# A change to a kernel

A Trainium2 kernel in raw Bass. Each change is traced through the code before it is run; then its result is given, and at the end why.

## The inputs

From the reference program:

~~~python
D_MODEL = 1024
BATCH = 1
SEQ = 512
DEPTH = 2
N_A_LAYERS = DEPTH // 2
N_B_LAYERS = DEPTH - N_A_LAYERS
HEAD_DIM = 128
GDN_HEADS = 6
GDN_WIDTH = GDN_HEADS * HEAD_DIM
CONV_WIDTH = 4
CHUNK = 64
FOX_HEADS = 6
FOX_WIDTH = FOX_HEADS * HEAD_DIM
Q_BLOCK = 128
MEM_LEN = 256
MEM_HEADS = 4
MEM_HEAD_DIM = 64
MEM_WIDTH = MEM_HEADS * MEM_HEAD_DIM
MIX_WIDTH = GDN_WIDTH + MEM_WIDTH
A_IN_WIDTH = 4 * GDN_WIDTH + 2 * GDN_HEADS + MEM_WIDTH
B_IN_WIDTH = FOX_WIDTH + MEM_WIDTH
KV_WIDTH = 2 * FOX_WIDTH + FOX_HEADS
FFN_HIDDEN = 2816
EPS = 1e-6
NEG_INF = -1e30
kernel_name = "yoco_gdn_fox_macaron_memory"
~~~

The reference program's inputs, by name, type and shape:

~~~text
x: float32 [1, 512, 1024]
mem: float32 [1, 256, 1024]
ffn1_norm: float32 [2, 1024]
ffn1_w_gate_up: float32 [2, 1024, 5632]
ffn1_w_down: float32 [2, 2816, 1024]
mix_norm: float32 [2, 1024]
ffn2_norm: float32 [2, 1024]
ffn2_w_gate_up: float32 [2, 1024, 5632]
ffn2_w_down: float32 [2, 2816, 1024]
gdn_w_in: float32 [1, 1024, 3340]
gdn_conv: float32 [1, 4, 2304]
gdn_A_log: float32 [1, 6]
gdn_dt_bias: float32 [1, 6]
gdn_out_norm: float32 [1, 128]
fox_w_in: float32 [1, 1024, 1024]
w_out: float32 [2, 1024, 1024]
mem_norm: float32 [1024]
mem_w_kv: float32 [2, 1024, 512]
kv_norm: float32 [1024]
kv_w: float32 [1024, 1542]
kv_b_f: float32 [6]
final_norm: float32 [1024]
~~~

## The kernel

This version passes the check below. Parts that the changes do not touch are left out, as marked.

~~~python
import math
from contextlib import ExitStack
import concourse.bass as bass
from concourse import mybir
F32 = mybir.dt.float32
F32R = mybir.dt.float32r
ALU = mybir.AluOpType
ACT = mybir.ActivationFunctionType
AX_X = mybir.AxisListType.X
P = 128
D_MODEL = 1024
SEQ = 512
DEPTH = 2
HEAD = 128
HEADS = 6
WIDTH = HEADS * HEAD
CONV = 4
CHUNK = 64
MEM_LEN = 256
MEM_HEADS = 4
MEM_HEAD = 64
MEM_WIDTH = MEM_HEADS * MEM_HEAD
FFN = 2816
EPS = 1e-6
NEG_INF = -1e30
KT = D_MODEL // P
TT = SEQ // P
MT = MEM_LEN // P
NP = FFN // P
HALF = NP // 2
FULL_UNIT = KT * 2 * P
DOWN_UNIT = HALF * P
ROW_B = 32
G_FFN1, G_MIX, G_FFN2, G_KV, G_FINAL, G_MEM = 0, 2 * KT, 4 * KT, 6 * KT, 7 * KT, 8 * KT
G_OUT = 9 * KT
GAINS = 9 * KT + 1
def unit_plan(phases):
    first_unit, first_group, sizes = {}, {}, []
    group = 0
    for name in phases:
        kind = name.rstrip("0123456789")
        first_unit[name], first_group[name] = len(sizes), group
# ... lines 43 to 70 left out
def build_trunk(nc, mem, x, ffn1_norm, ffn1_gu, ffn1_down, mix_norm, ffn2_norm, ffn2_gu, ffn2_down,
# ... lines 72 to 87 left out
    with ExitStack() as ctx:
        def sem(name):
            return ctx.enter_context(nc.semaphore(name))
        base = (nc.sbuf_base + 63) // 64 * 64
        space = nc.sbuf_usable_end - base - 64
        ctx.enter_context(nc.sbuf_tensor("arena", [P, space // 4], F32))
        cursor = [base]
        def words(shape):
            n = 1
            for s in shape[1:]:
                n *= s
            return (4 * n + 31) // 32 * 32
        def place(name, shape, dtype=F32, at=None):
            where = cursor[0] if at is None else at
            t = nc.alloc_sbuf_tensor_at(name, shape, dtype, offset=where)
            if at is None:
                cursor[0] += words(shape)
            assert where + words(shape) <= nc.sbuf_usable_end
            return t
        class Region:
            def __init__(self, start, size):
                self.next, self.end = start, start + size
            def put(self, name, shape, dtype=F32):
                t = place(name, shape, dtype, at=self.next)
                self.next += words(shape)
                assert self.next <= self.end, name
                return t
# ... lines 115 to 125 left out
        mem_v = place("mem_v", [P, DEPTH, MT, MEM_WIDTH])
        pair_at = cursor[0]
        PAIR_BYTES = 8224
        gate_up = place("gate_up", [P, 2, 2, SEQ])
        cursor[0] = pair_at + PAIR_BYTES
        raw, w_hi, w_lo, slot_at = [], [], [], []
        for s in range(2):
            slot_at.append(cursor[0])
            raw.append(place(f"raw{s}", [P, FULL_UNIT]))
            w_hi.append(place(f"w_hi{s}", [P, FULL_UNIT], F32R))
            w_lo.append(place(f"w_lo{s}", [P, FULL_UNIT], F32R))
        x_at, X_BYTES = cursor[0], 2 * KT * SEQ * 4
        x_hi = place("x_hi", [P, KT, SEQ], F32R)
        x_lo = place("x_lo", [P, KT, SEQ], F32R)
        h_at, H_BYTES = cursor[0], 2 * NP * SEQ * 4
        hid_hi = place("hid_hi", [P, NP, SEQ], F32R)
        hid_lo = place("hid_lo", [P, NP, SEQ], F32R)
        start = Region(h_at, H_BYTES)
        mem_tok = start.put("mem_tok", [P, MT, D_MODEL])
        x_tok = start.put("x_tok", [P, TT, D_MODEL])
# ... lines 146 to 172 left out
        core = Region(slot_at[1], x_at - slot_at[1] + X_BYTES)
# ... lines 174 to 185 left out
        FOX_DEEP = 6
# ... lines 187 to 205 left out
        ps = ctx.enter_context(nc.psum_tensor("ps", [P, 8, SEQ], F32))
        CONSTS = 2
        MIXER_CONSTS, FOX_CONSTS = 28, 2
        releases = {"wout0": 0, "kv0": 1, "wout1": 2}
        N_REL = KT - 1
        SETS = ((4, 6), (0, 2))
        def heads_of(b):
            return ps[:, b:b + 2, :].rearrange("p b n -> p (b n)")[:, 0:WIDTH].rearrange(
                "p (h n) -> p h n", h=HEADS)
        MIX_ORDER = (*range(HEADS, KT), *range(HEADS))
        values_at = ((), (), (0, 1), (2, 3, 4, 5))
        def step_of(p, lv):
            return (p // 2) * 2 * (HEADS - 1) + 2 * (lv - 1) + p % 2
        def pair_cols(p):
            return slice(p * P, (p + 1) * P)
        def over_columns(a, n):
            return a.rearrange("p (h o) -> p h o", o=1).broadcast_to([P, a.shape[1], n])
        def over_heads(a, n=HEADS):
            return a.rearrange("p (o n) -> p o n", o=1).broadcast_to([P, n, a.shape[1]])
        mem_in, gains_in, x_in, conv_in_sem, small_in = (sem(n) for n in (
            "mem_in", "gains_in", "x_in", "conv_w_in", "small_in"))
        consts = sem("consts")
        dve_consts = sem("dve_consts")
        table_tr, tables = sem("table_tr"), sem("tables")
        raw_in = [sem(f"raw_in{s}") for s in range(2)]
        hi_ready, lo_ready = sem("hi_ready"), sem("lo_ready")
        unit_done = sem("unit_done")
        turned = sem("turned")
        evac = sem("evac")
        sq_ready, sum_zero, sum_ready = sem("sq_ready"), sem("sum_zero"), sem("sum_ready")
        sum_done = sem("sum_done")
        rms_ready, rstd_ready = sem("rms_ready"), sem("rstd_ready")
        x_hi_ready, x_ready = sem("x_hi_ready"), sem("x_ready")
        x_free = sem("x_free")
# ... lines 240 to 281 left out
        out_rows = out.rearrange("b (t p) d -> p (b t) d", p=P)
        def blocks(w):
            return w.rearrange("(k p) n -> p k n", p=P)
        ffn_gu = [blocks(w[l]) for l in range(DEPTH) for w in (ffn1_gu, ffn2_gu)]
        ffn_down = [blocks(w[l]) for l in range(DEPTH) for w in (ffn1_down, ffn2_down)]
        def slot(u0):
            return u0 % 2
        def weights_landed(u0, i=0):
            return 32 * (u0 // 2 + 1) + 32 * i
        block = ctx.enter_context(nc.Block())
        @block.sync
        def _(sp):
            def load(u0, parts, i=0):
                if u0 >= 2:
                    sp.wait_ge(lo_ready, u0 - 1 + 2 * i)
                for dst, src in parts:
                    sp.dma_start(dst, src).then_inc(raw_in[slot(u0)], 16)
            def load_cols(u0, w, col, i=0, width=2 * P):
                dst = raw[slot(u0)][:, 0:KT * width].rearrange("p (k n) -> p k n", k=KT)
                half = KT // 2
                load(u0, [(dst[:, a:a + half, :], w[:, a:a + half, bass.ds(col, width)])
                          for a in (0, half)], i)
            def load_gate_up(u0, w, n, i=0):
                dst = raw[slot(u0)][:].rearrange("p (k g n) -> p k g n", k=KT, g=2)
                load(u0, [(dst[:, :, g, :], w[:, :, bass.ds(g * FFN + n, P)]) for g in (0, 1)], i)
            def load_down(u0, w, half, n, i=0):
                dst = raw[slot(u0)][:, 0:DOWN_UNIT].rearrange("p (k n) -> p k n", k=HALF)
                cut = HALF // 2
                load(u0, [(dst[:, a:b, :], w[:, half * HALF + a:half * HALF + b, bass.ds(n, P)])
                          for a, b in ((0, cut), (cut, HALF))], i)
            for name in phases:
                kind, idx = name[:-1], int(name[-1])
                u = first_unit[name]
                if kind == "memtr":
                    sp.dma_start(mem_tok[:], mem_rows).then_inc(mem_in, 16)
                elif kind == "memkv":
                    if idx == 0:
                        sp.wait_ge(x_in, 16 * TT)
                    for n in range(2):
                        load_cols(u + n, blocks(mem_w_kv[idx]), n * MEM_WIDTH)
# ... lines 322 to 324 left out
                    with sp.Fori(0, NP // 2 - 1) as i:
                        for j in range(2):
                            load_gate_up(u + 2 + j, ffn_gu[idx], (2 * i + (2 + j)) * P, i)
                elif kind == "down":
                    with sp.Fori(0, KT) as m:
                        for half in range(2):
                            load_down(u + half, ffn_down[idx], half, m * P, m)
                elif kind == "gdnin":
                    w = blocks(gdn_w_in[0])
                    dst = raw[slot(u)][:, 0:KT * P].rearrange("p (k n) -> p k n", k=KT)
                    a_col = 4 * WIDTH
                    load(u, [(dst[:, :, 0:ROW_B], w[:, :, a_col:a_col + ROW_B]),
                             (dst[:, :, ROW_B:P], w[:, :, a_col + HEADS:a_col + HEADS + P - ROW_B])])
                    for n in range(12):
                        load_cols(u + 1 + n, w, n * 2 * P)
                    load_cols(u + 13, w, 4 * WIDTH + 2 * HEADS)
                elif kind == "foxin":
                    for n in range(4):
                        load_cols(u + n, blocks(fox_w_in[0]), n * 2 * P)
                elif kind == "wout":
                    for n in range(KT // 2):
                        if idx == 0 and n == 1:
                            sp.wait_ge(w_prod, TT)
                        load_cols(u + n, blocks(w_out[idx]), n * 2 * P)
                elif kind == "kv":
                    w = blocks(kv_w)
                    dst = raw[slot(u)][:, 0:KT * P].rearrange("p (k n) -> p k n", k=KT)
                    load(u, [(dst[:, :, 0:HEADS], w[:, :, 2 * WIDTH:2 * WIDTH + HEADS]),
                             (dst[:, :, HEADS:P], w[:, :, 0:P - HEADS])])
                    for n in range(HEADS):
                        load_cols(u + 1 + n, w, n * 2 * P)
                elif kind == "final":
                    for t in range(TT):
                        sp.wait_ge((y_ready, y_ready_odd)[t % 2], t // 2 + 1)
                        sp.dma_start(out_rows[:, t, :], y_tok[:, t, :]).then_inc(out_done, 16)
                    sp.wait_ge(out_done, 16 * TT)
        @block.tensor
        def _(pe):
            def bank_of(g0):
                return 2 * (g0 % 2)
            def bank_free(g0, i=0):
                if g0 >= 2:
                    pe.wait_ge(evac, g0 - 1 + 2 * i)
            def split_products(dst, hi, lo, xh, xl, first, last):
                nc.tensor.matmul(dst, hi, xh, start=first, stop=False)
                nc.tensor.matmul(dst, hi, xl, start=False, stop=False)
                return nc.tensor.matmul(dst, lo, xh, start=False, stop=last)
            def unit(u0, g0, xh, xl, i=0, outs=2, tokens=SEQ, feed=None, ready=x_ready, release=False,
                     order=range(KT)):
                s, width = slot(u0), outs * P
                pe.wait_ge(lo_ready, u0 + 1 + 2 * i)
                bank_free(g0, i)
                for i_c, c in enumerate(order):
                    if feed is not None:
                        pe.wait_ge(ready, feed + i_c + 1)
                    for o in range(outs):
                        at = c * width + o * P
                        last = split_products(ps[:, bank_of(g0) + o, 0:tokens], w_hi[s][:, at:at + P],
                                              w_lo[s][:, at:at + P], xh[:, c, :], xl[:, c, :],
                                              i_c == 0, i_c == KT - 1)
                    if release and i_c < KT - 1:
                        last.then_inc(x_free, 1)
                last.then_inc(unit_done, 1)
            def down_tile(u0, g0, hid_wait=None, i=0):
                for half in range(2):
                    s = slot(u0 + half)
                    pe.wait_ge(lo_ready, u0 + half + 1 + 4 * i)
                    if half == 0:
                        bank_free(g0, i)
                    if hid_wait is not None:
                        pe.wait_ge(hid_ready, hid_wait + (half + 1) * HALF)
                    for c in range(HALF):
                        n = half * HALF + c
                        last = split_products(ps[:, bank_of(g0), :], w_hi[s][:, c * P:(c + 1) * P],
                                              w_lo[s][:, c * P:(c + 1) * P], hid_hi[:, n, :],
                                              hid_lo[:, n, :], n == 0, n == NP - 1)
                    last.then_inc(unit_done, 1)
            def spread_sum(name, tokens=SEQ):
                pe.wait_ge(sum_ready, KT * (sums_before[name] + 1))
                nc.tensor.matmul(ps[:, 4, 0:tokens], ones[:], square_sum[:, 0:tokens],
                                 start=True, stop=True).then_inc(sum_done, 1)
            def memory_attention(idx, qm):
                def scores(hd):
                    t, r0, n = hd // 2, MEM_HEAD * (hd % 2), MEM_HEADS * idx + hd
                    if hd >= 2:
                        pe.wait_ge(ma_exp, n - 1)
                    for i in range(TT):
                        last = nc.tensor.matmul(
                            ps[:, (4, 2)[hd % 2] + i // 2, (i % 2) * MEM_LEN:(i % 2 + 1) * MEM_LEN],
                            qm[r0:r0 + MEM_HEAD, t, i * P:(i + 1) * P],
                            mem_k[r0:r0 + MEM_HEAD, idx, t, :], start=True, stop=True)
                    last.then_inc(ma_score, 1)
# ... lines 417 to 440 left out
            for name in phases:
# ... lines 442 to 528 left out
                elif kind == "gdn":
# ... lines 530 to 536 left out
                    def each_head(dst, lhs, rhs, signal):
                        for hd in range(HEADS):
                            last = nc.tensor.matmul(dst[:, hd, :], lhs(hd), rhs(hd), start=True, stop=True)
                        last.then_inc(signal, 1)
                    def turn_heads(dst, src, signal):
                        for hd in range(HEADS):
                            last = nc.tensor.transpose(dst[:, hd, :], src(hd), ident[:])
                        last.then_inc(signal, 1)
                    def output_sum(p):
                        b0, flat = SETS[p % 2][1], o_sq[p % 2][:].rearrange("p h n -> p (h n)")
                        pe.wait_ge(o_sq_ready, p + 1)
                        nc.tensor.matmul(ps[:, b0, :], ones[:], flat[:, 0:SEQ], start=True, stop=True)
                        nc.tensor.matmul(ps[:, b0 + 1, 0:WIDTH - SEQ], ones[:], flat[:, SEQ:WIDTH],
                                         start=True, stop=True).then_inc(o_sum, 1)
                    def gram_product(p):
                        cs = pair_cols(p)
                        if p >= 2:
                            pe.wait_ge(v_new_ready if p % 2 == 0 else state_ready, 4 * (p // 2))
                        each_head(first[p % 2], lambda hd: k[:, hd, cs], lambda hd: k[:, hd, cs], gram)
                    def turn_keys(p):
                        cs = pair_cols(p)
                        if p >= 2:
                            pe.wait_ge(o_log, p - 1)
                        turn_heads(second[p % 2], lambda hd: k[:, hd, cs], k_turned)
                    def turn_values(p):
                        cs = pair_cols(p)
                        pe.wait_ge(low_ready, p + 1)
                        turn_heads(first[p % 2], lambda hd: v[:, hd, cs], v_turned)
                    def query_product(p):
                        cs = pair_cols(p)
                        pe.wait_ge(k_tok_ready, p + 1)
                        each_head(second[p % 2], lambda hd: k[:, hd, cs], lambda hd: q[:, hd, cs], qk)
                    def spread_g(p):
                        cs = pair_cols(p)
                        pe.wait_ge(v_tok_ready, p + 1)
                        each_head(first[p % 2], lambda hd: pick[0:HEADS, hd, :],
                                  lambda hd: gate_rows[0:HEADS, cs], pair_g)
# ... lines 574 to 687 left out
                    def spread_c(hd):
                        if hd >= 2:
                            pe.wait_ge(fb_ready, TT * (hd - 1))
                        nc.tensor.matmul(ps[:, hd % 2, :], fpick[0:HEADS, hd, :], c_rows[0:HEADS, :],
                                         start=True, stop=True).then_inc(fc_spread, 1)
# ... lines 693 to 734 left out
                    for t in range(TT):
                        last = nc.tensor.matmul(ps[:, 4, t:t + 1], square_sum[:, t * P:(t + 1) * P],
                                                ones[:, 0:1], start=True, stop=True)
                    last.then_inc(sum_done, 1)
        @block.scalar
        def _(act):
            def round_hi(u, i=0):
                if not isinstance(u, int) or u < units:
                    n, s = unit_words[u], slot(u)
                    act.wait_ge(raw_in[s], weights_landed(u, i))
                    if u >= 2:
                        act.wait_ge(unit_done, u - 1 + 2 * i)
                    nc.scalar.activation(w_hi[s][:, 0:n], raw[s][:, 0:n], ACT.Copy).then_inc(hi_ready, 1)
            def feed_hi(dst, src, gain):
                nc.scalar.activation(dst, src, ACT.Copy, scale=gain).then_inc(x_hi_ready, 1)
            def square_free(name, c, i=0):
                done = KT * sums_before[name] + c
                if done >= 2:
                    act.wait_ge(sum_ready, done - 1 + 2 * i)
            def square(name, b, c, src, tokens=SEQ, looped=False):
                if not looped:
                    square_free(name, c)
                nc.scalar.activation(gate_up[:, b, 0, 0:tokens], src, ACT.Square).then_inc(sq_ready, 1)
            def root_mean_square(name, dst, tokens=SEQ):
                act.wait_ge(sum_done, sums_before[name] + 1)
                nc.scalar.activation(dst, ps[:, 4, 0:tokens], ACT.Sqrt, scale=1.0 / D_MODEL,
                                     bias=eps[:, 0:1]).then_inc(rms_ready, 1)
            def memory_attention(idx):
                if idx == 0:
                    act.wait_ge(evac, first_group["gdnin0"] + 14)
                def exponentials(hd):
                    b = hd % 2
                    act.wait_ge(ma_bias, MEM_HEADS * idx + hd + 1)
                    for i in range(TT):
                        last = nc.scalar.activation(
                            mp[b][:, i, :], ps[:, (4, 2)[b] + i // 2, (i % 2) * MEM_LEN:(i % 2 + 1) * MEM_LEN],
                            ACT.Exp, scale=MEM_HEAD ** -0.5, bias=m_stat[:, b, 1, i:i + 1],
                            accum_out=m_stat[:, b, 2, i:i + 1])
                    last.then_inc(ma_exp, 1)
                exponentials(0)
                for hd in range(MEM_HEADS):
# ... lines 776 to 779 left out
                    if hd:
                        act.wait_ge(ma_pv, n)
                    nc.scalar.activation(mpt[:], ps[:, 6:8, :], ACT.Copy).then_inc(ma_copied, 1)
            def mix_memory_hi(qm):
                for t in range(MT):
                    nc.scalar.activation(x_hi[:, HEADS + t, :], qm[:, t, :], ACT.Copy).then_inc(mix_hi, 1)
            for name in phases:
                kind, idx = name[:-1], int(name[-1])
# ... lines 788 to 820 left out
                elif kind == "up":
                    if fed_by[name] != "kv0":
                        root_mean_square(fed_by[name], rstd[:])
                    def step(n, j, i=0):
                        round_hi(u + n + 2, i)
                        act.wait_ge(evac, g + n + 1 + 2 * i)
                        nc.scalar.activation(gate_up[:, j, 0, :], gate_up[:, j, 0, :],
                                             ACT.Silu).then_inc(silu_ready, 1)
                        act.wait_ge(prod_ready, NP * idx + n + 1 + 2 * i)
                        at = n + 2 * i
                        nc.scalar.activation(hid_hi[:, bass.ds(at, 1), :], gate_up[:, j, 0:1, :],
                                             ACT.Copy).then_inc(hid_hi_ready, 1)
                    with act.Fori(0, NP // 2 - 1) as i:
                        for j in range(2):
# ... lines 835 to 838 left out
                    def step(m, j, i=0):
                        for half in range(2):
                            round_hi_4(u + 2 * m + half + 2, i)
                        square_free(name, m, i)
                        act.wait_ge(evac, g + m + 1 + 2 * i)
                        c = m + 2 * i
                        act.wait_ge(tables, 2)
                        if name != last_update:
                            feed_hi(x_hi[:, bass.ds(c, 1), :], h[:, bass.ds(c, 1), :],
                                    gains[:, bass.ds(gain + c, 1)])
                        square(name, j, m, h[:, bass.ds(c, 1), :].rearrange("p a n -> p (a n)"), looped=True)
                    def round_hi_4(w, i):
                        round_hi(w, 2 * i)
# ... lines 852 to 911 left out
                elif kind == "gdn":
                    memory_attention(0)
                    first, second = ([heads_of(s[i]) for s in SETS] for i in range(2))
                    for p0 in range(0, TT, 2):
# ... lines 916 to 921 left out
                        for lv in range(1, HEADS):
                            for p in both:
                                e, n = p % 2, step_of(p, lv)
                                act.wait_ge(inv_turned, n + 1)
                                if n >= 2:
                                    act.wait_ge(y_prod, n - 1)
                                nc.scalar.activation(inv[e][:], first[e], ACT.Copy).then_inc(inv_ready, 1)
                            for p in both:
                                e, n = p % 2, step_of(p, lv)
                                act.wait_ge(y_prod, n + 1)
                                if n >= 2:
                                    act.wait_ge(z_prod, n - 1)
                                nc.scalar.activation(step_y[e][:], first[e], ACT.Copy).then_inc(step_y_ready, 1)
                        for p in both:
                            act.wait_ge(u_prod, p + 1)
                            nc.scalar.activation(v[:, :, pair_cols(p)], first[p % 2], ACT.Copy).then_inc(u_ready, 1)
                        for p in both:
                            e = p % 2
                            act.wait_ge(o_prod, 2 * (p + 1))
                            if p >= 2:
                                act.wait_ge(o_done, p - 1)
                            nc.scalar.activation(o_pair[e][:], second[e], ACT.Copy).then_inc(o_copied, 1)
                            act.wait_ge(o_copied, p + 1)
                            nc.scalar.activation(o_sq[e][:], o_pair[e][:], ACT.Square).then_inc(o_sq_ready, 1)
# ... lines 946 to 955 left out
                elif kind == "wout":
# ... lines 957 to 962 left out
                    for c in range(HEADS):
                        nc.scalar.activation(x_hi[:, c, :], qs[:, c, :], ACT.Copy).then_inc(mix_hi, 1)
                    for n in range(KT // 2):
                        act.wait_ge(evac, g + n + 1)
# ... lines 967 to 978 left out
                elif kind == "kv":
                    root_mean_square(fed_by[name], rstd[:])
                    for n in range(1 + HEADS):
                        if n == HEADS:
                            act.wait_ge(unit_done, u + n + 1)
                            c = KT - 1
                            feed_hi(x_hi[:, c, :], h[:, c, :], gains[:, gain + c:gain + c + 1])
# ... lines 986 to 1007 left out
                elif kind == "fox":
                    memory_attention(1)
                    def bias_of(n):
                        hd, i = divmod(n, TT)
                        if i == 0:
                            act.wait_ge(fc_spread, hd + 1)
                        if n >= 3:
                            act.wait_ge(f_biased, n - 2)
                        nc.scalar.activation(bias_ts[n % 3][:, 0:(i + 1) * P], ps[:, hd % 2, 0:(i + 1) * P],
                                             ACT.Identity, scale=-1.0,
                                             bias=c_cols[:, i, hd:hd + 1]).then_inc(fb_ready, 1)
                    bias_of(0)
                    bias_of(1)
                    for n in range(HEADS * TT + 3):
# ... lines 1022 to 1029 left out
                        if n >= 3:
# ... lines 1031 to 1035 left out
                            nc.scalar.activation(fpt[m % 2][:, 0:(i + 1) * P], ps[:, 6 + m % 2, 0:(i + 1) * P],
                                                 ACT.Copy).then_inc(f_copied, 1)
                elif kind == "final":
                    root_mean_square(last_update, small[:, 4:8], TT)
                    for t in (1, 3):
                        act.wait_ge(y_moved, KT)
                        act.wait_ge(y_scale, 1)
                        nc.scalar.activation(y_tok[:, t, :], y_tok[:, t, :], ACT.Copy,
                                             scale=small[:, 4 + t:5 + t]).then_inc(y_ready_odd, 1)
        @block.vector
        def _(dve):
            def cut_lo(u, i=0):
                if u < units:
                    n, s = unit_words[u], slot(u)
                    dve.wait_ge(hi_ready, u + 1 + 2 * i)
                    nc.vector.tensor_tensor(w_lo[s][:, 0:n], raw[s][:, 0:n],
                                            w_hi[s][:, 0:n].bitcast(F32), ALU.subtract).then_inc(lo_ready, 1)
            def feed_lo(name, dst, src, gain, hi, c, i=0):
                dve.wait_ge(x_hi_ready, KT * feeds_before[name] + c + 1 + 2 * i)
                nc.vector.scalar_tensor_tensor(dst, src, gain, hi.bitcast(F32), op0=ALU.mult,
                                               op1=ALU.subtract).then_inc(x_ready, 1)
            def bank_of(g0):
                return 2 * (g0 % 2)
            def output_scale(p):
                dve.wait_ge(o_inv, p + 1)
                e = p % 2
                nc.vector.scalar_tensor_tensor(o_pair[e][:], o_pair[e][:], gains[:, G_OUT:G_OUT + 1], o_rms[e][:],
                                               op0=ALU.mult, op1=ALU.mult).then_inc(o_scaled, 1)
            def reciprocal_of_rms(name, dst):
                n = sums_before[name] + 1
                dve.wait_ge(rms_ready, n)
                nc.vector.reciprocal(dst, dst).then_inc(rstd_ready, 1)
                dve.wait_ge(rstd_ready, n)
            def scaled(dst, g0, outs, scale, tokens=SEQ, signal=None):
                src = ps[:, bank_of(g0):bank_of(g0) + outs, 0:tokens]
                by = scale.rearrange("p (o n) -> p o n", o=1).broadcast_to([P, outs, tokens])
                nc.vector.tensor_tensor(dst, src, by, ALU.mult).then_inc(evac, 1)
            nc.vector.memset(ones[:], 1.0).then_inc(dve_consts, 1)
            nc.vector.memset(eps[:, 0:1], EPS)
            nc.vector.memset(eps[:, 1:2], -0.5 * math.log(HEAD)).then_inc(dve_consts, 1)
            def times_beta(hd):
                dve.wait_ge(decay_ready, hd + 1)
                nc.vector.tensor_tensor(decay_beta[:, hd, :], ps[:, 5 + 2 * (hd % 2), :], decay[:, hd, :],
                                        ALU.mult).then_inc(decay_beta_ready, 1)
            def memory_attention(idx, qm):
                def negative_max(hd):
                    n, b = MEM_HEADS * idx + hd, hd % 2
                    dve.wait_ge(ma_score, n + 1)
                    bank = (4, 2)[b]
                    src = ps[:, bank:bank + 2, :].rearrange("p b (i m) -> p (b i) m", i=2)
                    nc.vector.tensor_reduce(m_stat[:, b, 0, :], src, AX_X, ALU.max,
                                            negate=True).then_inc(ma_max, 1)
                    dve.wait_ge(ma_max, n + 1)
                    nc.vector.tensor_scalar(m_stat[:, b, 1, :], m_stat[:, b, 0, :], MEM_HEAD ** -0.5, None,
                                            op0=ALU.mult).then_inc(ma_bias, 1)
                def results(hd):
                    r0 = MEM_HEAD * (hd % 2)
                    dve.wait_ge(ma_pv, MEM_HEADS * idx + hd + 1)
                    nc.vector.tensor_copy(qm[r0:r0 + MEM_HEAD, hd // 2, :],
                                          ps[r0:r0 + MEM_HEAD, hd % 2, :]).then_inc(ma_out, 1)
# ... lines 1096 to 1111 left out
            def mix_memory_lo(idx, qm):
                for t in range(MT):
                    dve.wait_ge(mix_hi, KT * idx + t + 1)
                    nc.vector.tensor_tensor(x_lo[:, HEADS + t, :], qm[:, t, :],
                                            x_hi[:, HEADS + t, :].bitcast(F32), ALU.subtract).then_inc(mix_ready, 1)
            for name in phases:
                kind, idx = name[:-1], int(name[-1])
# ... lines 1119 to 1137 left out
                elif kind == "memkv":
                    for n in range(2):
                        if (idx, n) == (0, 0):
                            reciprocal_of_rms("memtr0", rstd_mem[:])
                        dve.wait_ge(unit_done, u + n + 1)
                        dst = mem_k[:, idx] if n == 0 else mem_vt[:, idx]
                        scaled(dst, g + n, 2, rstd_mem[:], MEM_LEN)
# ... lines 1145 to 1160 left out
                elif kind == "up":
# ... lines 1162 to 1166 left out
                    def step(n, j, i=0):
                        dve.wait_ge(unit_done, u + n + 1 + 2 * i)
                        scaled(gate_up[:, j], g + n, 2, rstd[:])
                        cut_lo(u + n + 2, i)
                        dve.wait_ge(hid_hi_ready, NP * idx + n + 1 + 2 * i)
                        at = n + 2 * i
                        nc.vector.tensor_tensor(hid_lo[:, bass.ds(at, 1), :], gate_up[:, j, 0:1, :],
                                                hid_hi[:, bass.ds(at, 1), :].bitcast(F32),
                                                ALU.subtract).then_inc(hid_ready, 1)
                    with dve.Fori(0, NP // 2 - 1) as i:
                        for j in range(2):
# ... lines 1178 to 1180 left out
                elif kind == "down":
                    def step(m, j, i=0):
                        dve.wait_ge(unit_done, u + 2 * m + 1 + 4 * i)
                        cut_lo(u + 2 * m + 2, 2 * i)
                        dve.wait_ge(unit_done, u + 2 * m + 2 + 4 * i)
                        c = m + 2 * i
                        nc.vector.scalar_tensor_tensor(
                            h[:, bass.ds(c, 1), :], ps[:, bank_of(g + m):bank_of(g + m) + 1, :], 0.5,
                            h[:, bass.ds(c, 1), :], op0=ALU.mult, op1=ALU.add).then_inc(evac, 1)
                        if name != last_update:
                            feed_lo(name, x_lo[:, bass.ds(c, 1), :], h[:, bass.ds(c, 1), :],
# ... lines 1192 to 1203 left out
                elif kind == "gdnin":
# ... lines 1205 to 1207 left out
                    def gate_chain():
# ... lines 1209 to 1227 left out
                        nc.vector.tensor_tensor(a.rearrange("h (c t) -> h c t", t=CHUNK),
                                                chunks[:, :, CHUNK - 1:].broadcast_to([HEADS, SEQ // CHUNK, CHUNK]),
                                                chunks, ALU.subtract).then_inc(row_d, 1)
                    def beta_decay_row():
                        dve.wait_ge(row_a, 7)
                        dve.wait_ge(row_d, 7)
                        nc.vector.tensor_tensor(gate_rows[2 * ROW_B:2 * ROW_B + HEADS, :],
                                                gate_rows[ROW_B:ROW_B + HEADS, :],
                                                c_rows[ROW_B:ROW_B + HEADS, :], ALU.mult).then_inc(row_d, 1)
                    for n in range(14):
                        dve.wait_ge(unit_done, u + n + 1)
                        b0 = bank_of(g + n)
                        if n == 0:
# ... lines 1241 to 1279 left out
                        if 8 <= n <= 13:
# ... lines 1281 to 1284 left out
                            nc.vector.tensor_tensor(dst, ps[:, 4 + 2 * (hd % 2), :].rearrange("p (t n) -> p t n", t=TT),
                                                    gate_cols[:, :, 0, hd:hd + 1].broadcast_to([P, TT, P]),
                                                    ALU.subtract).then_inc(diff_step, 1)
                            dve.wait_ge(diff_step, hd + 1)
                            nc.vector.tensor_scalar(decay[:, hd, :], decay[:, hd, :], 0.0, None,
                                                    op0=ALU.min).then_inc(diff_ready, 1)
                elif kind == "gdn":
                    memory_attention(0, q_mem)
                    first, second = ([heads_of(s[i]) for s in SETS] for i in range(2))
                    nc.vector.memset(state[0][:], 0.0).then_inc(state_zero, 1)
                    def col(p, a):
                        return over_columns(gate_cols[:, p, a, 0:HEADS], P)
                    def lower(p):
                        cs = pair_cols(p)
                        dve.wait_ge(gram, p + 1)
                        nc.vector.tensor_tensor(decay_beta[:, :, cs], first[p % 2], decay_beta[:, :, cs],
                                                ALU.mult).then_inc(low_ready, 1)
                    def token_keys(p):
                        e = p % 2
                        dve.wait_ge(k_turned, p + 1)
                        nc.vector.tensor_tensor(k_tail[e][:], second[e], col(p, 3), ALU.mult)
                        if p >= 2:
                            dve.wait_ge(o_sum, p - 1)
                        nc.vector.tensor_tensor(k_rhs[e][:], second[e], col(p, 2), ALU.mult).then_inc(k_tok_ready, 1)
                    def token_values(p):
                        e = p % 2
                        dve.wait_ge(v_turned, p + 1)
                        if p >= 2:
                            dve.wait_ge(o_scaled, p - 1)
                        nc.vector.tensor_tensor(v_rhs[e][:], first[e], col(p, 1), ALU.mult).then_inc(v_tok_ready, 1)
                    def decayed_scores(p):
                        cs = pair_cols(p)
                        dve.wait_ge(qk, p + 1)
                        nc.vector.tensor_tensor(decay[:, :, cs], second[p % 2], decay[:, :, cs],
                                                ALU.mult).then_inc(qk_ready, 1)
# ... lines 1320 to 1472 left out
            def constant(ins):
                made[0] += 1
                ins.then_inc(consts, 1)
                pool.wait_ge(consts, made[0])
# ... lines 1477 to 1479 left out
            def add_square(name, b, c, tokens=SEQ, i=0):
                done = KT * sums_before[name] + c
                pool.wait_ge(sq_ready, done + 1 + 2 * i)
                if done >= 1:
                    pool.wait_ge(sum_ready, done + 2 * i)
                nc.gpsimd.tensor_tensor(square_sum[:, 0:tokens], square_sum[:, 0:tokens],
                                        gate_up[:, b, 0, 0:tokens], ALU.add).then_inc(sum_ready, 1)
            def clear_sum(name):
                n = sums_before[name]
                if n:
                    pool.wait_ge(sum_done, n)
                nc.gpsimd.memset(square_sum[:], 0.0).then_inc(sum_zero, 1)
                pool.wait_ge(sum_zero, n + 1)
# ... lines 1493 to 1499 left out
                    def step(n, j, i=0):
                        pool.wait_ge(silu_ready, NP * idx + n + 1 + 2 * i)
                        nc.gpsimd.tensor_tensor(gate_up[:, j, 0, :], gate_up[:, j, 0, :],
                                                gate_up[:, j, 1, :], ALU.mult).then_inc(prod_ready, 1)
# ... lines 1504 to 1515 left out
                    def constant2(ins):
                        n_made[0] += 1
                        ins.then_inc(mixer_consts, 1)
                        pool.wait_ge(mixer_consts, n_made[0])
                    def keep(dst, compare, base, pattern, multiplier, fill):
                        constant2(nc.gpsimd.affine_select(out=dst, in_=dst, compare_op=compare, fill=fill, base=base,
                                                          pattern=pattern, channel_multiplier=multiplier))
# ... lines 1523 to 1552 left out
                    def gate_output(p):
                        cs = pair_cols(p)
                        pool.wait_ge(o_scaled, p + 1)
                        nc.gpsimd.tensor_tensor(q[:, :, cs], o_pair[p % 2][:], z[:, :, cs], ALU.mult).then_inc(o_done, 1)
# ... lines 1557 to 1618 left out
_INS = ["mem", "x", "ffn1_norm", "ffn1_w_gate_up", "ffn1_w_down", "mix_norm", "ffn2_norm",
# ... lines 1620 to 1622 left out
PHASES = ["memtr0", "xtr0", "memkv0", "memkv1", "memvtr0", "up0", "down0", "gdnin0", "gdn0", "wout0",
          "up1", "down1", "kv0", "up2", "down2", "foxin0", "fox0", "wout1", "up3", "down3", "final0"]
def kernel(**inputs):
# ... lines 1626 to 1630 left out
    for name in _INS:
        a = np.ascontiguousarray(inputs[name])
        arrays[f"in_{name}"] = a
        args.append(nc.dram_tensor(f"in_{name}", a.shape, mybir.dt.from_np(a.dtype), kind="ExternalInput").ap())
    kv_spill = nc.dram_tensor("kv_spill", (P, 2 * HEADS, SEQ), F32, kind="Internal").ap()
    out = nc.dram_tensor("out_0", (1, SEQ, D_MODEL), F32, kind="ExternalOutput").ap()
# ... lines 1637 to 1640 left out
~~~

## The check

Each version is built for the chip and then run in the instruction-level simulator with its race detector on. The run must end, and the outputs must be finite and agree with the reference within bounds. A version can fail by a data race, a semaphore race, a deadlock, NaN or inf, wrong values, a read of memory that it has not written, or a refusal by the build. The simulator fills memory that was never written with NaN and refuses most reads of bytes that still belong to an earlier tile. The race detector takes semaphore waits and drains, with what follows from them, as order. Queue order serves between TensorE's matmuls and transposes, except in the row-tile case below; on another engine it does not order a compute instruction's write after an earlier compute instruction's read, whatever the distance. It also counts as data races, when nothing orders them, two engines on one PSUM bank and 32-partition quadrant, reads included; two matmuls from different row tiles of one tiling mode into one bank and quadrant; and two Pool instructions in which different Q7 cores both read or both write the same 16 partitions, the cores being counted from each operand's start partition. A wait on an engine's compute instruction covers its earlier compute instructions. Most reads of SBUF or PSUM bytes last written under another tensor's name are refused, padding included.

## Change 1, to the kernel above

~~~diff
--- before.py
+++ after.py
@@ -30,6 +30,7 @@
 HALF = NP // 2
 FULL_UNIT = KT * 2 * P
 DOWN_UNIT = HALF * P
+DOWN_CUT = FULL_UNIT // 2 // P
 ROW_B = 32
 G_FFN1, G_MIX, G_FFN2, G_KV, G_FINAL, G_MEM = 0, 2 * KT, 4 * KT, 6 * KT, 7 * KT, 8 * KT
 G_OUT = 9 * KT
@@ -132,8 +133,9 @@
         for s in range(2):
             slot_at.append(cursor[0])
             raw.append(place(f"raw{s}", [P, FULL_UNIT]))
+            w_lo.append(place(f"w_lo{s}", [P, FULL_UNIT], F32R, at=slot_at[s]))
             w_hi.append(place(f"w_hi{s}", [P, FULL_UNIT], F32R))
-            w_lo.append(place(f"w_lo{s}", [P, FULL_UNIT], F32R))
+        cursor[0] += 8192
         x_at, X_BYTES = cursor[0], 2 * KT * SEQ * 4
         x_hi = place("x_hi", [P, KT, SEQ], F32R)
         x_lo = place("x_lo", [P, KT, SEQ], F32R)
@@ -227,7 +229,8 @@
         consts = sem("consts")
         dve_consts = sem("dve_consts")
         table_tr, tables = sem("table_tr"), sem("tables")
-        raw_in = [sem(f"raw_in{s}") for s in range(2)]
+        raw_in = [[sem(f"raw_in{s}_{half}") for half in range(2)] for s in range(2)]
+        half_used = sem("half_used")
         hi_ready, lo_ready = sem("hi_ready"), sem("lo_ready")
         unit_done = sem("unit_done")
         turned = sem("turned")
@@ -288,27 +291,38 @@
             return u0 % 2
         def weights_landed(u0, i=0):
             return 32 * (u0 // 2 + 1) + 32 * i
+        def half_of(t, n, half):
+            if n == KT * P:
+                return t[:].rearrange("p (k n) -> p k n", k=KT)[:, half * KT // 2:(half + 1) * KT // 2, 0:P]
+            cut = FULL_UNIT // 2
+            return t[:, half * cut:cut + half * (n - cut)]
         block = ctx.enter_context(nc.Block())
         @block.sync
         def _(sp):
-            def load(u0, parts, i=0):
+            def load(u0, half, parts, i=0):
                 if u0 >= 2:
-                    sp.wait_ge(lo_ready, u0 - 1 + 2 * i)
+                    sp.wait_ge((half_used, unit_done)[half], u0 - 1 + 2 * i)
                 for dst, src in parts:
-                    sp.dma_start(dst, src).then_inc(raw_in[slot(u0)], 16)
+                    sp.dma_start(dst, src).then_inc(raw_in[slot(u0)][half], 16)
             def load_cols(u0, w, col, i=0, width=2 * P):
                 dst = raw[slot(u0)][:, 0:KT * width].rearrange("p (k n) -> p k n", k=KT)
-                half = KT // 2
-                load(u0, [(dst[:, a:a + half, :], w[:, a:a + half, bass.ds(col, width)])
-                          for a in (0, half)], i)
+                for half in range(2):
+                    k0 = half * KT // 2
+                    load(u0, half, [(dst[:, k:k + 2, :], w[:, k:k + 2, bass.ds(col, width)]) for k in (k0, k0 + 2)], i)
             def load_gate_up(u0, w, n, i=0):
                 dst = raw[slot(u0)][:].rearrange("p (k g n) -> p k g n", k=KT, g=2)
-                load(u0, [(dst[:, :, g, :], w[:, :, bass.ds(g * FFN + n, P)]) for g in (0, 1)], i)
-            def load_down(u0, w, half, n, i=0):
+                for half in range(2):
+                    ks = slice(half * KT // 2, (half + 1) * KT // 2)
+                    load(u0, half, [(dst[:, ks, g, :], w[:, ks, bass.ds(g * FFN + n, P)]) for g in (0, 1)], i)
+            def load_down(u0, w, part, n, i=0):
                 dst = raw[slot(u0)][:, 0:DOWN_UNIT].rearrange("p (k n) -> p k n", k=HALF)
-                cut = HALF // 2
-                load(u0, [(dst[:, a:b, :], w[:, half * HALF + a:half * HALF + b, bass.ds(n, P)])
-                          for a, b in ((0, cut), (cut, HALF))], i)
+                for half, cuts in enumerate(((0, 4, DOWN_CUT), (DOWN_CUT, DOWN_CUT + 1, HALF))):
+                    load(u0, half, [(dst[:, a:b, :], w[:, part * HALF + a:part * HALF + b, bass.ds(n, P)])
+                                    for a, b in zip(cuts, cuts[1:])], i)
+            def load_rows(u0, parts):
+                for half in range(2):
+                    ks = slice(half * KT // 2, (half + 1) * KT // 2)
+                    load(u0, half, [(dst[:, ks, :], src[:, ks, :]) for dst, src in parts])
             for name in phases:
                 kind, idx = name[:-1], int(name[-1])
                 u = first_unit[name]
@@ -331,10 +345,10 @@
                             load_down(u + half, ffn_down[idx], half, m * P, m)
                 elif kind == "gdnin":
                     w = blocks(gdn_w_in[0])
-                    dst = raw[slot(u)][:, 0:KT * P].rearrange("p (k n) -> p k n", k=KT)
+                    dst = raw[slot(u)][:].rearrange("p (k n) -> p k n", k=KT)[:, :, 0:P]
                     a_col = 4 * WIDTH
-                    load(u, [(dst[:, :, 0:ROW_B], w[:, :, a_col:a_col + ROW_B]),
-                             (dst[:, :, ROW_B:P], w[:, :, a_col + HEADS:a_col + HEADS + P - ROW_B])])
+                    load_rows(u, [(dst[:, :, 0:ROW_B], w[:, :, a_col:a_col + ROW_B]),
+                                  (dst[:, :, ROW_B:P], w[:, :, a_col + HEADS:a_col + HEADS + P - ROW_B])])
                     for n in range(12):
                         load_cols(u + 1 + n, w, n * 2 * P)
                     load_cols(u + 13, w, 4 * WIDTH + 2 * HEADS)
@@ -348,9 +362,9 @@
                         load_cols(u + n, blocks(w_out[idx]), n * 2 * P)
                 elif kind == "kv":
                     w = blocks(kv_w)
-                    dst = raw[slot(u)][:, 0:KT * P].rearrange("p (k n) -> p k n", k=KT)
-                    load(u, [(dst[:, :, 0:HEADS], w[:, :, 2 * WIDTH:2 * WIDTH + HEADS]),
-                             (dst[:, :, HEADS:P], w[:, :, 0:P - HEADS])])
+                    dst = raw[slot(u)][:].rearrange("p (k n) -> p k n", k=KT)[:, :, 0:P]
+                    load_rows(u, [(dst[:, :, 0:HEADS], w[:, :, 2 * WIDTH:2 * WIDTH + HEADS]),
+                                  (dst[:, :, HEADS:P], w[:, :, 0:P - HEADS])])
                     for n in range(HEADS):
                         load_cols(u + 1 + n, w, n * 2 * P)
                 elif kind == "final":
@@ -371,10 +385,12 @@
                 return nc.tensor.matmul(dst, lo, xh, start=False, stop=last)
             def unit(u0, g0, xh, xl, i=0, outs=2, tokens=SEQ, feed=None, ready=x_ready, release=False,
                      order=range(KT)):
-                s, width = slot(u0), outs * P
-                pe.wait_ge(lo_ready, u0 + 1 + 2 * i)
+                s, width = slot(u0), 2 * P
+                pe.wait_ge(lo_ready, 2 * u0 + (1 if order == range(KT) else 2) + 4 * i)
                 bank_free(g0, i)
                 for i_c, c in enumerate(order):
+                    if i_c == KT // 2 and order == range(KT):
+                        pe.wait_ge(lo_ready, 2 * u0 + 2 + 4 * i)
                     if feed is not None:
                         pe.wait_ge(ready, feed + i_c + 1)
                     for o in range(outs):
@@ -382,22 +398,28 @@
                         last = split_products(ps[:, bank_of(g0) + o, 0:tokens], w_hi[s][:, at:at + P],
                                               w_lo[s][:, at:at + P], xh[:, c, :], xl[:, c, :],
                                               i_c == 0, i_c == KT - 1)
+                        if (c, o) == (KT // 2, 0):
+                            last.then_inc(half_used, 1)
                     if release and i_c < KT - 1:
                         last.then_inc(x_free, 1)
                 last.then_inc(unit_done, 1)
             def down_tile(u0, g0, hid_wait=None, i=0):
                 for half in range(2):
                     s = slot(u0 + half)
-                    pe.wait_ge(lo_ready, u0 + half + 1 + 4 * i)
+                    pe.wait_ge(lo_ready, 2 * (u0 + half) + 1 + 8 * i)
                     if half == 0:
                         bank_free(g0, i)
                     if hid_wait is not None:
                         pe.wait_ge(hid_ready, hid_wait + (half + 1) * HALF)
                     for c in range(HALF):
                         n = half * HALF + c
+                        if c == DOWN_CUT:
+                            pe.wait_ge(lo_ready, 2 * (u0 + half) + 2 + 8 * i)
                         last = split_products(ps[:, bank_of(g0), :], w_hi[s][:, c * P:(c + 1) * P],
                                               w_lo[s][:, c * P:(c + 1) * P], hid_hi[:, n, :],
                                               hid_lo[:, n, :], n == 0, n == NP - 1)
+                        if c == DOWN_CUT:
+                            last.then_inc(half_used, 1)
                     last.then_inc(unit_done, 1)
             def spread_sum(name, tokens=SEQ):
                 pe.wait_ge(sum_ready, KT * (sums_before[name] + 1))
@@ -741,10 +763,10 @@
             def round_hi(u, i=0):
                 if not isinstance(u, int) or u < units:
                     n, s = unit_words[u], slot(u)
-                    act.wait_ge(raw_in[s], weights_landed(u, i))
-                    if u >= 2:
-                        act.wait_ge(unit_done, u - 1 + 2 * i)
-                    nc.scalar.activation(w_hi[s][:, 0:n], raw[s][:, 0:n], ACT.Copy).then_inc(hi_ready, 1)
+                    for half in range(2):
+                        act.wait_ge(raw_in[s][half], weights_landed(u, i))
+                        nc.scalar.activation(half_of(w_hi[s], n, half), half_of(raw[s], n, half),
+                                             ACT.Copy).then_inc(hi_ready, 1)
             def feed_hi(dst, src, gain):
                 nc.scalar.activation(dst, src, ACT.Copy, scale=gain).then_inc(x_hi_ready, 1)
             def square_free(name, c, i=0):
@@ -1047,9 +1069,11 @@
             def cut_lo(u, i=0):
                 if u < units:
                     n, s = unit_words[u], slot(u)
-                    dve.wait_ge(hi_ready, u + 1 + 2 * i)
-                    nc.vector.tensor_tensor(w_lo[s][:, 0:n], raw[s][:, 0:n],
-                                            w_hi[s][:, 0:n].bitcast(F32), ALU.subtract).then_inc(lo_ready, 1)
+                    for half in range(2):
+                        dve.wait_ge(hi_ready, 2 * u + half + 1 + 4 * i)
+                        nc.vector.tensor_tensor(half_of(w_lo[s], n, half), half_of(raw[s], n, half),
+                                                half_of(w_hi[s], n, half).bitcast(F32),
+                                                ALU.subtract).then_inc(lo_ready, 1)
             def feed_lo(name, dst, src, gain, hi, c, i=0):
                 dve.wait_ge(x_hi_ready, KT * feeds_before[name] + c + 1 + 2 * i)
                 nc.vector.scalar_tensor_tensor(dst, src, gain, hi.bitcast(F32), op0=ALU.mult,
~~~

### Trace

1. The hunks, in order.
 - `DOWN_CUT = FULL_UNIT // 2 // P`, a new constant.
 - `w_lo[s]` moves onto `raw[s]`'s bytes, and `cursor[0] += 8192` follows the slot loop.
 - `raw_in` becomes two semaphores per slot, and `half_used` is new.
 - `half_of` cuts a unit's words in two.
 - `load` and its four callers work by half, waiting on `half_used` or `unit_done` in place of `lo_ready`.
 - The 128-column units of `gdnin` and `kv` spread to a row pitch of 256 words.
 - `unit` and `down_tile` get two `lo_ready` waits and a `half_used` increment.
 - `round_hi` loses its `unit_done` wait and issues two copies.
 - `cut_lo` issues two subtracts.

2. Space. A slot held 3 x 8192 = 24576 bytes per partition and now holds 16384. `core` spans `x_at - slot_at[1] + X_BYTES`; with the added 8192, `x_at - slot_at[1]` is 16384 + 8192 = 24576, as before. The total shrinks by 8192. Whether any left-out line builds a region on `slot_at[0]` is not visible, so nothing rests on that.

3. Do the cuts agree? `FULL_UNIT` is 2048 words, so `cut` is 1024 and `DOWN_CUT` is 8.
 - Full unit: halves 0:1024 and 1024:2048. The loads use k 0..3 and 4..7 at 256 words each, so they match.
 - Down unit, n = 1408: `half_of` gives 0:1024 and 1024:1408. The loads cover blocks 0..7 (cuts 0, 4, 8) and 8..10 (cuts 8, 9, 11), so they match.
 - Narrow unit, n = 1024: `half_of` takes k 0..3 or 4..7 and columns 0:128 of each 256. `load_rows` fills 0:32 and 32:128 (or 0:6 and 6:128) of the same rows. PE reads at `c * width + o * P` with `width = 2 * P` and one output, inside those columns. `unit_plan` is partly left out; the old load and read of `0:KT * P` agree with 1024 for this unit.
 
 Every word that `round_hi` reads was written under `raw`.

4. DMA counts. Each `load` call has exactly two parts: k pairs, two gates, two cuts, or two column groups. So each `raw_in[s][half]` rises by 32 per unit, which is what `weights_landed` = 32 * (u // 2 + 1) expects. For u = 4 (slot 0, third use) it is 96. In `down`, `round_hi_4` passes 2*i, hence 64 more per trip, for two more units in each slot. The Trainium skill's DMA page warns that two DMAs sharing a semaphore can fill each other's count. Within one unit the wait is for both in full. The next unit's pair is issued only after PE has used the earlier one, which follows ACT's wait. That suspicion closes.

5. Does the alias break the naming rule? Sequence for unit u, half 0: DMA writes `raw`, ACT reads `raw` into `w_hi`, and DVE reads `raw` and `w_hi` and writes `w_lo` over the same words, element on element. PE reads `w_lo`, now last written under that name. Unit u+2 then rewrites `raw` before ACT reads it. The half boundary is word 1024, byte 4096, so a reload of half 0 never touches the words that PE still reads as `w_lo` half 1. No read meets the wrong name.

6. Can DMA for unit u overwrite half 0 while PE reads unit u-2? SP waits `half_used >= u - 1`, so units 0..u-2 have each signalled once. In `unit` the signal is on (c, o) = (4, 0), after c = 0..3 with both outputs. With `MIX_ORDER` (6, 7, 0..5), c = 4 comes seventh, again after 0..3. In `down_tile` it is at c = 8, after blocks 0..7. The tensor engine page says matmuls start and complete in program order, so the signal covers the first half. Half 1 waits `unit_done >= u - 1`, the end of unit u-2. Both reloads are ordered.

7. `round_hi` dropped `act.wait_ge(unit_done, u - 1 + 2 * i)`. What now protects `w_hi[s]`? Its half 0 is written after `raw_in[s][0]`, whose DMA SP issued after `half_used >= u - 1`; half 1 likewise after `unit_done >= u - 1`. The chain PE, SP, DMA, ACT is all semaphores. Later ACT writes that leaned on the dropped wait still get `unit_done >= u - 1` through half 1. DVE's reads of the old `w_hi` precede PE's use through `lo_ready`. No order is lost.

8. `hi_ready` and `lo_ready` counts, now two per unit.
 - Unit 0: DVE waits 1 then 2; PE waits 1, then 2 at i_c = 4.
 - Looped `up` trip i adds two units: `cut_lo` adds 4*i and `unit` adds 4*i.
 - `down` trip i adds four units: `cut_lo(..., 2 * i)` gives 8*i and `down_tile` adds 8*i.
 - `order == range(KT)` is false for the tuple `MIX_ORDER`, so that unit waits for 2*u0 + 2 at the start, needed because c = 6 comes first.
 
 All agree. Left-out lines that named `lo_ready` or `raw_in` by the old count would be wrong; none is printed.

9. Double increments on one matmul? `release` and `unit_done` use the last output of a column. With two outputs, `half_used` sits on o = 0, another instruction. The narrow unit puts it on its only output at c = 4, and `unit_done` comes at c = 7. In `down_tile` they are at c = 8 and c = 10. Only a narrow unit with `release` would combine two, and no printed line makes one.

10. Deadlock? SP's new wait for unit u is progress of unit u-2, which ACT formerly waited for itself before the same copy. In `up`, ACT's `round_hi(u + n + 2)` needs `unit_done >= u + n + 1`, which PE reaches from cuts made in earlier steps. In `down`, `cut_lo(u + 2 * m + 2, 2 * i)` follows DVE's wait for unit u+2m. SP can stall longer, but its printed work is weight loads, the first input load and the output after all units. `wout0` n = 1 still waits `w_prod` first. No cycle appears.

11. The slot-1 overlap with `core`. Unit 55 (`gdnin`'s last) uses slot 1, then mixer tensors take it, and unit 57 returns after `w_prod >= TT`. `w_lo` now falls on the words that the DMA itself rewrites under that wait, and `w_hi` keeps its offset from `slot_at[1]`. Could an early mixer write hit `w_lo` bytes that PE still reads? The old bytes there were `raw`, freed by `lo_ready`. The first mixer writers are partly left out (`memory_attention`'s printed ACT part waits on `evac` of all 14 groups), so this remains a small doubt, not a fault.

12. Operands. The copies and subtracts are three-dimensional or flat SBUF slices over 128 partitions, with partition in dim 0; `bitcast(F32)` on a slice keeps four-byte elements. DVE's fp32 two-tensor subtract has no two-port mode by the Vector engine page, so exact in-place overlap is elementwise.

13. Weighing. No printed line gives a fault. The riskiest new access is the reload of `raw` half 0 over `w_lo` while PE is still inside the unit; `sp.wait_ge((half_used, unit_done)[half], u0 - 1 + 2 * i)` closes it, with the signal placed past the first half. The remaining doubt lies in left-out region and mixer lines. The forecast is a pass.

Verdict before the run: it passes the check (chance of passing: 83 in 100).

### Result

The version passed the check. It also gave the right result on a Trainium2 chip.

## Why change 1 passed

A near version failed with a data race:

~~~text
RaceCondition: Single-core race (core 0)
WRITE(raw1_65) without proper synchronization with prior op READ(w_lo1_66) which is PE instruction #1824, but this WRITE is only synchronized with PE instructions through #1821. The current op is SDMA packets on HWDGE queue of SP (qSPDynamicHW) engines 0,1,2,3,4,5,6,7,8,9,10,11,12,13,14,15 (#174 on engine 0).
Prior Instruction I-1752 :  PE Matmult out=[dt.float32@ps_set+1024:[[4096, 128], [1, 512]]] in=[dt.float32r@hid_hi_70_set+8704:[[11264, 128], [1, 512]], dt.float32r@w_lo1_66_set+768:[[2048, 128], [1, 128]]] start_tensor_calc=False stop_tensor_calc=False tile_size=(128, 128) tile_position=(0, 0) 
[cut]
~~~

From that version to this one (the hunks that bear on the fault; 5 others are left out):

~~~diff
--- before.py
+++ after.py
@@ -31,5 +31,5 @@
 FULL_UNIT = KT * 2 * P
 DOWN_UNIT = HALF * P
-SPLIT = {FULL_UNIT: FULL_UNIT // 2, DOWN_UNIT: HALF // 2 * P, KT * P: KT * P // 2}
+DOWN_CUT = FULL_UNIT // 2 // P
 ROW_B = 32
 G_FFN1, G_MIX, G_FFN2, G_KV, G_FINAL, G_MEM = 0, 2 * KT, 4 * KT, 6 * KT, 7 * KT, 8 * KT
@@ -292,6 +292,9 @@
         def weights_landed(u0, i=0):
             return 32 * (u0 // 2 + 1) + 32 * i
-        def half_of(n, half):
-            return (slice(0, SPLIT[n]), slice(SPLIT[n], n))[half]
+        def half_of(t, n, half):
+            if n == KT * P:
+                return t[:].rearrange("p (k n) -> p k n", k=KT)[:, half * KT // 2:(half + 1) * KT // 2, 0:P]
+            cut = FULL_UNIT // 2
+            return t[:, half * cut:cut + half * (n - cut)]
         block = ctx.enter_context(nc.Block())
         @block.sync
@@ -314,5 +317,5 @@
             def load_down(u0, w, part, n, i=0):
                 dst = raw[slot(u0)][:, 0:DOWN_UNIT].rearrange("p (k n) -> p k n", k=HALF)
-                for half, cuts in enumerate(((0, 3, 5), (5, 8, HALF))):
+                for half, cuts in enumerate(((0, 4, DOWN_CUT), (DOWN_CUT, DOWN_CUT + 1, HALF))):
                     load(u0, half, [(dst[:, a:b, :], w[:, part * HALF + a:part * HALF + b, bass.ds(n, P)])
                                     for a, b in zip(cuts, cuts[1:])], i)
@@ -411,10 +414,10 @@
                     for c in range(HALF):
                         n = half * HALF + c
-                        if c == HALF // 2:
+                        if c == DOWN_CUT:
                             pe.wait_ge(lo_ready, 2 * (u0 + half) + 2 + 8 * i)
                         last = split_products(ps[:, bank_of(g0), :], w_hi[s][:, c * P:(c + 1) * P],
                                               w_lo[s][:, c * P:(c + 1) * P], hid_hi[:, n, :],
                                               hid_lo[:, n, :], n == 0, n == NP - 1)
-                        if c == HALF // 2:
+                        if c == DOWN_CUT:
                             last.then_inc(half_used, 1)
                     last.then_inc(unit_done, 1)
~~~

The place most likely to break is SP reloading `raw[s]` half 0 while PE still reads `w_lo[s]`, which now lies on the same bytes. The wait `sp.wait_ge((half_used, unit_done)[half], u0 - 1 + 2 * i)` is safe only if unit u-2 signalled past every word that unit u's half 0 rewrites. The two units may be of different kinds; one cut shared by all kinds ensures it. Here it is word 1024: `DOWN_CUT` is 2048 // 2 // 128 = 8, and `half_of` cuts at `FULL_UNIT // 2`.

The near version cut each kind separately: a full unit at 1024, a down unit at 5 * 128 = 640, with `half_used` on c = 5. A full unit following a down unit in the slot could rewrite 0:1024 while blocks 6 and 7 were still to be read.

The message fits. `w_lo1_66_set+768` is block 6, and `hid_hi` +8704 is n = 17 = 11 + 6. The read is #1824, and the write is ordered only through #1821, three matmuls earlier, at c = 5. The message names only `raw1` as the bytes written, but of the half 0 reloads only a full unit's reaches word 768: by the near version's `SPLIT`, half 0 ended at word 640 in a down unit and at 512 in a narrow one.

The deciding rule comes from the code and the message: where a DMA reloads bytes that PE reads, a semaphore wait must cover the last read of the bytes rewritten.

The trace in hindsight. The forecast was right. Steps 3, 5 and 6 decided it: every unit kind divides at word 1024, and `half_used` rises at c = 4 of a full unit or c = 8 of a down unit, past all of half 0. That is exactly what the near version lacked, although the steps did not name the danger of unlike kinds following each other in one slot. Steps 2, 8, 9 and 11 left room for left-out regions, waits, callers and mixer writers. The pass settles these for this version in the simulator, and the chip run gave the right result.

To carry over. When a buffer is reloaded in parts on a part-way signal, compare the words rewritten by the new unit with the words the previous user of that slot had finished at its signal, for every pair of unit kinds that can follow each other.
